# A change to a kernel

A Trainium2 kernel in raw Bass. Each change is traced through the code before it is run; then its result is given, and at the end why.

## The inputs

From the reference program:

~~~python
D_MODEL = 1024
BATCH = 1
SEQ = 512
DEPTH = 2
DEC_BATCH = 8
DEC_SEQ = 4
PAST_LEN = 4096
PAGE_SIZE = 128
MIX_WIDTH = D_MODEL
GROUP_WIDTH = MIX_WIDTH // 4
CONV_CH = GROUP_WIDTH
CONV_WIDTH = 31
POOL_CH = GROUP_WIDTH
POOL_WINDOWS = (2, 4, 8, 16)
POOL_GROUP = POOL_CH // len(POOL_WINDOWS)
POOL_BUF = max(POOL_WINDOWS) - 1
ATT_HEADS = 4
ATT_KV_HEADS = 2
ATT_GROUP = ATT_HEADS // ATT_KV_HEADS
HEAD_DIM = GROUP_WIDTH // ATT_HEADS
ATT_SCALE = HEAD_DIM ** -0.5
CMP_BLOCK = 32
CMP_STRIDE = 16
SEL_BLOCK = 64
SEL_TOPN = 16
WINDOW = 512
SEL_QBLOCK = 16
WIN_QBLOCK = 128
N_BUCKETS = 32
MAX_DISTANCE = 128
GDN_HEADS = 4
GDN_DK = GROUP_WIDTH // GDN_HEADS
GDN_DV = GROUP_WIDTH // GDN_HEADS
GDN_QKV = GDN_HEADS * (2 * GDN_DK + GDN_DV)
GDN_CONV = 4
GDN_CHUNK = 64
D_FF = 4 * D_MODEL
DN_ALPHA = (2 * DEPTH) ** 0.25
DN_BETA = (8 * DEPTH) ** -0.25
LN_EPS = 1e-5
NEG = -1e30
FORCE = 1e4
IN_WIDTH = sum(SPLITS)
F32 = jnp.float32
~~~

The reference program's inputs, by name, type and shape:

~~~text
x_prompt: float32 [1, 512, 1024]
x_sample: float32 [8, 4, 1024]
cache_nsa_kv: float32 [2, 320, 128, 4, 2, 64]
cache_win_kv: float32 [2, 8, 512, 2, 2, 64]
state_conv: float32 [2, 8, 30, 256]
state_pool: float32 [2, 8, 15, 256]
state_gdn_conv: float32 [2, 8, 3, 768]
state_gdn: float32 [2, 8, 4, 64, 64]
page_table: int32 [8, 32]
w_in: float32 [2, 1024, 2836]
conv_dw: float32 [2, 31, 256]
conv_dw_b: float32 [2, 256]
conv_ln_g: float32 [2, 256]
conv_ln_b: float32 [2, 256]
conv_pw: float32 [2, 256, 256]
pool_w: float32 [2, 4, 64, 64]
pool_scale: float32 [2, 256]
cmp_pe: float32 [2, 2, 32, 64]
cmp_w1: float32 [2, 2, 2048, 64]
cmp_w2: float32 [2, 2, 64, 64]
gdn_conv_w: float32 [2, 4, 768]
gdn_a_log: float32 [2, 4]
gdn_dt_bias: float32 [2, 4]
gdn_norm_g: float32 [2, 64]
w_out: float32 [2, 1024, 1024]
ln1_g: float32 [2, 1024]
ln1_b: float32 [2, 1024]
w_up: float32 [2, 1024, 4096]
w_down: float32 [2, 4096, 1024]
ln2_g: float32 [2, 1024]
ln2_b: float32 [2, 1024]
rel_bias: float32 [32, 4]
~~~

## The kernel

This version passes the check below. Parts that the changes do not touch are left out, as marked.

~~~python
from contextlib import ExitStack, contextmanager
import numpy as np
import concourse.bass as bass
from concourse import mybir
F32 = mybir.dt.float32
I32 = mybir.dt.int32
ALU = mybir.AluOpType
ACT = mybir.ActivationFunctionType
AX = mybir.AxisListType
ds = bass.ds
P = 128
DEPTH, D, SEQ, NB, NT = 2, 1024, 512, 8, 4
PAST, PAGE = 4096, 128
NS = NB * NT
TOK = SEQ + NS
HALF = TOK // 2
KT = D // P
QT = SEQ // P
HD, HEADS, KVH, GRP = 64, 4, 2, 2
# ... lines 20 to 24 left out
NPG = PAST // PAGE
# ... lines 26 to 28 left out
STRIP = 896
LINE = 1024
T_CONV, T_GLU, T_POOL, T_Q, T_KV, T_GDN, T_Z, T_MISC = 0, 2, 4, 6, 8, 14, 20, 22
N_IN = 23
M_GATE, M_A, M_B, M_W = 0, 32, 64, 96
# ... lines 34 to 65 left out
    sb = s // NT
# ... lines 67 to 117 left out
def stage(nc, label, *names):
# ... lines 119 to 126 left out
class Serial:
    def __init__(self, eng, own):
        self.eng, self.own, self.count = eng, own, {}
    def __call__(self, ins, signal=None):
        sem = self.own if signal is None else signal
# ... lines 132 to 142 left out
def build(nc, io, where):
    POOL.clear()
    with ExitStack() as top:
        def sb(name, shape, dt=F32, ctx=top):
            return ctx.enter_context(nc.sbuf_tensor(name, shape, dt))
        S = Named(dict(nc=nc, io=io, where=where, sb=sb))
        S.xT = sb("xT", [P, KT, TOK])
        S.yT = sb("yT", [P, KT, TOK])
        S.cst = sb("cst", [P, where["line"][0]])
        S.C = {k: S.cst[0:r, o:o + n] for k, (o, r, n) in where.items() if k not in ("line", "s_line")}
        S.sbias = sb("sbias", [P, 416])
        S.pages = sb("pages", [1, NB * NPG], I32)
        S.psum = top.enter_context(nc.psum_tensor("psum", [P, 8, 512], F32))
# ... lines 156 to 186 stand in the diff
    nc, io = S.nc, S.io
    with ExitStack() as c:
        xn = S.sb("xn", [P, QT + 1, D], ctx=c)
        with stage(nc, "in", "loaded", "turned", "copied") as (block, s):
            @block.sync
            def _(sp):
                sp.dma_start(S.cst[:, :], io.cst[:, 0:S.where["line"][0]]).then_inc(s.loaded, 16)
                sp.dma_start(S.pages[:, :], io.page_table.rearrange("(a b) j -> a (b j)", a=1)).then_inc(s.loaded, 16)
                sp.dma_start(xn[:, 0:QT, :], io.x_prompt.rearrange("a (q p) n -> p (a q) n", p=P)).then_inc(s.loaded, 16)
                sp.dma_start(xn[0:NS, QT, :], io.x_sample.rearrange("b t n -> (b t) n")).then_inc(s.loaded, 16)
# ... lines 197 to 208 left out
            def _(dve):
                for q in range(QT + 1):
                    n = P if q < QT else NS
                    dve.wait_ge(s.turned, q + 1)
                    src = S.psum[:, 2 * (q % 2):2 * (q % 2) + 2, :].rearrange("p b (k n) -> p (b k) n", n=P)
                    dve.tensor_copy(S.xT[:, :, q * P:q * P + n], src[:, :, 0:n]).then_inc(s.copied, 1)
def bias_tables(S, ctx):
    nc, io, sb = S.nc, S.io, S.sb
# ... lines 217 to 223 left out
    with stage(nc, "bias", "loaded", "mask", "spread", "product", "copied", "stored") as (block, s):
        @block.sync
        def _(sp):
            sp.dma_start(line[:, :], io.cst[0:33, w["line"][0]:w["line"][0] + LINE]).then_inc(s.loaded, 16)
            sp.dma_start(sline[:, :, :], io.cst[0:33, w["s_line"][0]:w["s_line"][0] + NT * 416]
                         .rearrange("p (t n) -> p t n", t=NT)).then_inc(s.loaded, 16)
            sp.dma_start(rel[0:32, :], io.rel_bias).then_inc(s.loaded, 16)
            sp.wait_ge(s.copied, 2 * HEADS)
            sp.dma_start(io.line_dram.rearrange("h p n -> p h n"), rows[:, :, :]).then_inc(s.stored, 16)
            sp.wait_ge(s.stored, 16)
# ... lines 234 to 254 left out
        def _(pe):
            pe.wait_ge(s.spread, 2 + NT)
            for h in range(HEADS):
                for j in range(2):
                    n = 2 * h + j
                    if n >= 4:
                        pe.wait_ge(s.copied, n - 3)
                    pe.matmul(S.psum[:, n % 4, :], relp[:, h, :], line[:, j * 512:(j + 1) * 512],
                              start=True, stop=True).then_inc(s.product, 1)
# ... lines 264 to 270 stand in the diff
    def taken_before(t):
        return sum(on_dve(i) == on_dve(t) for i in range(t))
    slots, per, load, n_dmas = weights
    n_groups = -(-n_tiles // per)
    names = [f"loaded{i}" for i in range(slots)]
    with stage(nc, label, "product", "taken_dve", "taken_act", "rect_dve", "rect_act", "beside", *names, *more_names) as (block, s):
# ... lines 277 to 283 stand in the diff
        @block.tensor
        def _(pe):
# ... lines 286 to 292 stand in the diff
                    pe.wait_ge(s.taken_dve if on_dve(t - 4) else s.taken_act, taken_before(t - 4) + 1)
                for k in range(kt):
                    w = lhsT(t, k)
                    for h in range(2):
                        last = pe.matmul(psum[0:w.shape[1], 2 * (t % 4) + h, 0:HALF], w,
                                         moving(k)[:, h * HALF:(h + 1) * HALF], start=(k == 0), stop=(k == kt - 1))
# ... lines 299 to 302 left out
        def _(dve):
            for t in filter(on_dve, range(n_tiles)):
                dve.wait_ge(s.product, t + 1)
                evac_dve(dve, t, tile_of(t), s).then_inc(s.taken_dve, 1)
            if "vector" in more:
                more["vector"](dve, s)
# ... lines 309 to 321 left out
            def _(pool):
                more["gpsimd"](pool, s)
def layer(ap, l):
    dims = " ".join(f"d{i}" for i in range(len(ap.shape) - 2))
    return ap[ds(l, 1)].rearrange(f"a b {dims} -> (a b) {dims}")
def project_in(S, l, ctx):
    nc, io, sb, psum, C = S.nc, S.io, S.sb, S.psum, S.C
    conv_st = sb("conv_st", [120, 2, 256], ctx=ctx)
    pool_st = sb("pool_st", [120, 256], ctx=ctx)
    ring = sb("w_ring", [P, 3, KT, 256], ctx=ctx)
# ... lines 332 to 339 stand in the diff
            pool.memset(S.poolw[:, :, :], 0.0).then_inc(s.zero, 1)
            pool.memset(u[:, :, 0:CW - 1], 0.0).then_inc(s.zero, 1)
            pool.memset(v[:, :, 0:PBUF], 0.0).then_inc(s.zero, 1)
        @block.sync
        def _(sp):
            sp.dma_start(S.vrow[0:CW, :], layer(io.conv_dw, l)).then_inc(s.loaded, 16)
            for i, a in enumerate((io.conv_dw_b, io.conv_ln_g, io.conv_ln_b, io.pool_scale)):
                sp.dma_start(S.vrow[CW + i:CW + i + 1, :], a[ds(l, 1)]).then_inc(s.loaded, 16)
# ... lines 348 to 353 stand in the diff
            for c in range(2):
                f = slice(c * P, c * P + P)
                pe.transpose(psum[:, c, 0:35], S.vrow[:, f], C["ident"][0:35, 0:35]).then_inc(s.turned, 1)
                pe.transpose(psum[:, 2 + c, 0:120], pool_st[:, f], C["ident"][0:120, 0:120]).then_inc(s.turned, 1)
                for h in range(2):
                    pe.transpose(psum[:, 4 + 2 * c + h, 0:120], conv_st[:, h, f], C["ident"][0:120, 0:120]).then_inc(s.turned, 1)
        @block.vector
        def _(dve):
            for c in range(2):
                dve.wait_ge(s.turned, 4 * c + 4)
                dve.tensor_copy(S.cols[:, c, :], psum[:, c, 0:35]).then_inc(s.copied, 1)
                dve.tensor_copy(vs[:, c, :, 0:PBUF], psum[:, 2 + c, 0:120].rearrange("p (b w) -> p b w", b=NB)).then_inc(s.copied, 1)
                for h in range(2):
                    dve.tensor_copy(us[:, c, 4 * h:4 * h + 4, 0:CW - 1],
                                    psum[:, 4 + 2 * c + h, 0:120].rearrange("p (b w) -> p b w", b=4)).then_inc(s.copied, 1)
        @block.scalar
        def _(act):
            act.wait_ge(s.zero, 2)
            act.dma_start(misc[:, :, M_GATE:M_GATE + 12], w_in[:, :, 1792:1804]).then_inc(s.w_loaded, 16)
            act.dma_start(misc[:, :, M_A:M_A + 4], w_in[:, :, 2828:2832]).then_inc(s.w_loaded, 16)
            act.dma_start(misc[:, :, M_B:M_B + 4], w_in[:, :, 2832:2836]).then_inc(s.w_loaded, 16)
            for g in range(4):
                r = 64 * (g % 2)
# ... lines 377 to 391 stand in the diff
        return ring[:, (t // 2) % 3, k, (t % 2) * P:(t % 2) * P + P]
    def dest(t):
        return S.HC[:, t, :] if t < 6 else S.HT[:, t - 6, :]
    def on_dve(t):
        return t in (T_CONV, T_GLU, T_POOL)
    def evac_act(act, t, src, s):
# ... lines 398 to 402 left out
    def evac_dve(dve, t, src, s):
# ... lines 404 to 408 left out
    more = {"vector": lambda dve, s: glu_and_taps(S, dve, s), "gpsimd": lambda pool, s: window_sums(S, pool, s), T_GLU + 1: sigmoid}
    def keep_window(act, sem):
        for b in range(NB):
            act.dma_start(layer(io.sample_win, l)[b, 0:512 - NT].rearrange("w c k d -> w (c k d)"),
# ... lines 413 to 419 stand in the diff
    _, values = S.nc.values_load_multi_w_load_instructions(where, engines=[engine], min_val=0, max_val=S.io.n_pool - 1,
                                                           skip_runtime_bounds_check_because="each DMA checks its own bounds")
    return values
def conv_buffers(S, ctx):
    sb = S.sb
    S.vrow = sb("vrow", [35, 256], ctx=ctx)
    S.cols = sb("cols", [P, 2, 35], ctx=ctx)
    S.u = sb("u", [P, 2, CW - 1 + SEQ], ctx=ctx)
    S.us = sb("us", [P, 2, NB, CW - 1 + NT], ctx=ctx)
    S.v = sb("v", [P, 2, PBUF + SEQ], ctx=ctx)
    S.vs = sb("vs", [P, 2, NB, PBUF + NT], ctx=ctx)
    S.poolw = sb("poolw", [P, 2, P], ctx=ctx)
    S.pw = sb("pw", [P, 2, 256], ctx=ctx)
    S.pack = sb("pack", [P, 2, 3 * 120], ctx=ctx)
    S.acc = sb("acc", [P, 2, TOK], ctx=ctx)
    S.sums = [sb(f"sum{w}", [P, 2, PBUF + SEQ], ctx=ctx) for w in (2, 4, 8, 16)]
    S.sums_s = [sb(f"sums{w}", [P, 2, NB, PBUF + NT], ctx=ctx) for w in (2, 4, 8, 16)]
    S.pd = sb("pd", [P, 2, TOK], ctx=ctx)
# ... lines 438 to 457 left out
def window_sums(S, pool, s):
    HC, v, vs, us, pack, pd, sums, sums_s, C = S.HC, S.v, S.vs, S.us, S.pack, S.pd, S.sums, S.sums_s, S.C
# ... lines 460 to 486 left out
def conv_and_pool(S, l, ctx):
    nc, io, sb, psum, C = S.nc, S.io, S.sb, S.psum, S.C
    u, v, pack, acc, pd, cols, poolw, pw = S.u, S.v, S.pack, S.acc, S.pd, S.cols, S.poolw, S.pw
    nat = sb("nat", [120, 5, 256], ctx=ctx)
# ... lines 491 to 498 stand in the diff
            for c in range(2):
                dve.tensor_tensor(halves(acc[:, c, :]), halves(acc[:, c, :]), psum[:, 6:8, 0:HALF], ALU.subtract).then_inc(s.centred, 1)
            dve.wait_ge(s.rstd, 1)
            for c in range(2):
                dve.wait_ge(s.centred, 2)
# ... lines 504 to 536 left out
        def _(act):
# ... lines 538 to 546 left out
            act.activation(halves(rstd[:, :]), psum[:, 6:8, 0:HALF], ACT.Ln, bias=C["eps"][:, 0:1]).then_inc(s.ln, 1)
            act.wait_ge(s.ln, 1)
            act.activation(rstd[:, :], rstd[:, :], ACT.Exp, scale=-0.5).then_inc(s.rstd, 1)
            for c in range(2):
                act.wait_ge(s.normed, c + 1)
# ... lines 552 to 557 stand in the diff
            for h in range(2):
                sp.dma_start(layer(io.sample_conv, l)[4 * h:4 * h + 4].rearrange("b w c -> (b w) c"), nat[:, 2 + h, :]).then_inc(s.stored, 16)
            sp.dma_start(layer(io.sample_pool, l).rearrange("b w c -> (b w) c"), nat[:, 4, :]).then_inc(s.stored, 16)
            sp.wait_ge(s.stored, 80)
def attention_buffers(S, ctx):
    sb = S.sb
    S.st_sel = sb("st_sel", [P, NPG, P], ctx=ctx)
    S.st_win = sb("st_win", [P, 4, P], ctx=ctx)
    S.vc = sb("vc_s", [P, 2, NB, P], ctx=ctx)
    S.kv_s = sb("kv_s", [NS, 6 * P], ctx=ctx)
    S.pt_cmp = sb("pt_cmp", [P, 2, P], ctx=ctx)
    S.pt_new = sb("pt_new", [NS, 2, P], ctx=ctx)
# ... lines 570 to 622 stand in the diff
    kvn, kc, vc = S.kvn, S.kc_p, S.vc_p
# ... lines 624 to 631 stand in the diff
        def _(pool):
            for c in range(2):
                for k in range(KVH):
                    for i in range(2):
                        pool.tensor_copy(tok[HD * i:HD * i + HD, c, k, :],
# ... lines 637 to 642 stand in the diff
                if q >= 2:
                    pe.wait_ge(s.copied_act, q - 1)
                    pe.wait_ge(s.copied_dve, q - 1)
                for c in range(6):
# ... lines 647 to 652 stand in the diff
                    for j in range(8):
                        last = pe.matmul(psum[:, 4 + c, 32 * k:32 * k + 32], S.W1[:, c, j, :], tok[:, c, k, j::8],
                                         start=(j == 0), stop=(j == 7))
                last.then_inc(s.summed, 1)
            pe.wait_ge(s.swish, 2)
# ... lines 658 to 660 left out
        def _(act):
# ... lines 662 to 665 left out
                act.copy(dst, psum[0:n, 2 * (q % 2), :]).then_inc(s.copied_act, 1)
# ... lines 667 to 672 stand in the diff
            act.wait_ge(s.copied_dve, QT + 1)
            act.activation(S.gates[:, 0:QT, :], S.misc_n[:, 0:QT, M_GATE:M_GATE + 12], ACT.Sigmoid).then_inc(s.gates, 1)
# ... lines 675 to 686 stand in the diff
                    dve.tensor_tensor(hc[HD * k:HD * k + HD, c, :], by_head(psum[0:HD, 4 + c, 0:64])[:, k, 0:31], hb[:, c, k, :],
                                      ALU.add).then_inc(s.added, 1)
            dve.wait_ge(s.second, 2)
            dve.tensor_copy(kc[:, :], psum[:, 6, 0:31]).then_inc(s.kept, 1)
            dve.tensor_copy(vc[:, :], psum[0:31, 7, 0:P]).then_inc(s.kept, 1)
# ... lines 692 to 702 left out
def sample_scores(S, l, ctx):
    nc, io, sb, psum, C = S.nc, S.io, S.sb, S.psum, S.C
    H = lambda t: S.HT[:, t - 6, :]
    S.q_rows = sb("q_rows", [P, P], ctx=ctx)
    S.st_cmp = sb("st_cmp", [P, 2, P], ctx=ctx)
    with stage(nc, "q", "zero", "placed") as (block, s):
        @block.vector
        def _(dve):
            dve.memset(S.q_rows[:, :], 0.0).then_inc(s.zero, 1)
            dve.wait_ge(s.zero, 1)
            rows = S.q_rows[:, :].rearrange("p (b k g t) -> p b k g t", b=NB, k=KVH, g=GRP)
            for k in range(KVH):
                r = slice(64 * k, 64 * k + 64)
                for g in range(GRP):
                    dve.tensor_copy(rows[r, :, k, g, :], H(T_Q + g)[r, SEQ:].rearrange("p (b t) -> p b t", b=NB)).then_inc(s.placed, 1)
    with ExitStack() as c:
# ... lines 719 to 722 left out
        kt = sb("kt", [P, 2, gp * P], ctx=c)
# ... lines 724 to 731 left out
        with stage(nc, "scores", *names) as (block, s):
            loaded = [s.loaded0, s.loaded1, s.loaded2, s.loaded3]
# ... lines 734 to 741 left out
            def _(sp):
                def sequence(b, first):
                    for g in range(NG):
                        if not first or g >= slots:
                            sp.wait_ge(s.turned, b * NG + (g - slots + 1))
                        if g % 2 == 0:
                            numbers = page_numbers(S, mybir.EngineType.SP, b, g * gp, 2 * gp)
                        for j in range(gp):
                            page = numbers[(g % 2) * gp + j]
# ... lines 751 to 761 left out
            def _(pe):
# ... lines 763 to 823 left out
                def sequence(b, before):
                    first = before is None
# ... lines 826 to 845 left out
            def _(act):
# ... lines 847 to 853 left out
                def sequence(b, before):
                    first = before is None
# ... lines 856 to 881 left out
            def _(dve):
# ... lines 883 to 890 left out
                def sequence(b, before):
                    first = before is None
# ... lines 893 to 926 left out
def sample_softmax(S, l, ctx):
    nc, io, sb, psum, C = S.nc, S.io, S.sb, S.psum, S.C
# ... lines 929 to 959 left out
        def _(act):
            act.wait_ge(s.maxed, 1)
            act.activation(pc[:, 4:4 + NCB], pc[:, 4:4 + NCB], ACT.Exp, bias=stat[:, 0, 0:1], accum_out=stat[:, 0, 1:2]).then_inc(s.exped, 1)
            act.wait_ge(s.c_turned, 2)
            for j in range(2):
                m = P - j
                act.copy(pt_cmp[0:m, j, :], psum[0:m, 3, j * P:j * P + P]).then_inc(s.pt_copied, 1)
# ... lines 967 to 982 left out
            dve.tensor_scalar(diag[:, 0, :], C["ident"], gate[:, 0:1], None, ALU.mult).then_inc(s.diag, 1)
# ... lines 984 to 1044 left out
                dve.tensor_scalar(diag[:, br, :], C["ident"], stat[:, br, 2:3], None, ALU.mult).then_inc(s.diag, 1)
# ... lines 1046 to 1063 left out
def attention_outputs(S, l, ctx):
    nc, io, sb, psum, C = S.nc, S.io, S.sb, S.psum, S.C
    H = lambda t: S.HT[:, t - 6, :]
    kvn, kc, vc = S.kvn, S.kc_p, S.vc_p
    strip = sb("strip", [P, HEADS, STRIP], ctx=ctx)
    half = NPG // 2
    vsel = sb("vsel", [P, 2, half, P], ctx=ctx)
# ... lines 1071 to 1073 left out
    N = len(units)
    sc = sb("sc", [P, 3, 512], ctx=ctx)
    pt = sb("pt", [P, 3, 512], ctx=ctx)
    nmax = sb("nmax", [P, N], ctx=ctx)
    esum = sb("esum", [P, N], ctx=ctx)
# ... lines 1079 to 1090 stand in the diff
                for h in range(2):
                    if not first:
                        sp.wait_ge(s.part, b * 2 + (h - 1))
# ... lines 1094 to 1104 stand in the diff
            with sp.Fori(0, NB - 1) as i:
                sequence(i + 1, False)
        @block.tensor
        def _(pe):
            def sample_third(n):
                part, third = n // 3, n % 3
# ... lines 1111 to 1113 left out
                if h == 0 and third == 0:
# ... lines 1115 to 1120 left out
                        pe.matmul(o, S.pt_cmp[0:m, j, cols], S.vc[0:m, j, b, :], start=False, stop=False)
                    pe.wait_ge(s.window, 16 * b + 16)
# ... lines 1123 to 1129 stand in the diff
                    last.then_inc(s.part, 1)
            def scores(n):
                i, h, br = units[n]
                r = slice(64 * (h // GRP), 64 * (h // GRP) + 64)
# ... lines 1134 to 1160 left out
                last.then_inc(s.pv, 1)
            for n in range(N + 2):
# ... lines 1163 to 1172 stand in the diff
                last = pe.transpose(psum[:, 7, 16 * b:16 * b + 16], o_s[:, b, :], C["ident"][0:16, 0:16])
            last.then_inc(s.s_turned, 1)
            for i in range(QT):
                for c in range(2):
                    last = pe.transpose(psum[:, (6, 0)[c], i * P:i * P + P], o[:, i, c * P:c * P + P], C["ident"])
            last.then_inc(s.o_turned, 1)
        @block.scalar
        def _(act):
# ... lines 1181 to 1193 stand in the diff
                    if m >= 3:
                        act.wait_ge(s.pv, m - 2)
# ... lines 1196 to 1202 stand in the diff
        @block.vector
        def _(dve):
            step = Serial(dve, s.step)
            dve.wait_ge(s.strip, 16)
            for n in range(N + 2):
                if n < N:
# ... lines 1209 to 1211 left out
                    bias = strip[:, h, x0:x0 + 481:16] if br == 0 else strip[:, h, x0:512]
# ... lines 1213 to 1243 left out
def gated_delta(S, l, ctx):
    nc, io, sb, psum, C = S.nc, S.io, S.sb, S.psum, S.C
    H = lambda t: S.HT[:, t - 6, :]
    ident = C["ident"]
# ... lines 1248 to 1251 left out
    after = [C["after"]] * QT + [C["s_after"]]
# ... lines 1253 to 1286 left out
            def _(pool):
                for j in range(6):
                    x = H(T_GDN + j)[:, SEQ:].rearrange("p (b t) -> p b t", b=NB)
                    pool.tensor_copy(us[:, j, :, GC - 1:], x).then_inc(s.packed, 1)
                    pool.tensor_copy(pack[:, j, :].rearrange("p (b t) -> p b t", b=NB), x[:, :, 1:]).then_inc(s.packed, 1)
# ... lines 1292 to 1496 left out
    with ExitStack() as c:
# ... lines 1498 to 1500 left out
        N = len(units)
# ... lines 1502 to 1544 left out
            def _(pool):
                for m, (v, q) in enumerate(units):
                    n = rows[q]
                    if m >= 2:
                        pool.wait_ge(s.y, m - 1)
                    pool.tensor_tensor(lm[0:n, m % 2, :, 0:n], DTs(lt, q), bc_mid(C[f"level{v}"][0:n, 0:n], HEADS), ALU.mult).then_inc(s.lm, 1)
# ... lines 1551 to 1580 left out
    vb = sb("vb", [NS, HEADS, NB, HD], ctx=ctx)
# ... lines 1582 to 1593 stand in the diff
                n = rows[q]
                if q >= 2:
                    pe.wait_ge(s.uv_copied, q - 1)
                    pe.wait_ge(s.wt_copied, q - 1)
# ... lines 1598 to 1602 left out
        def _(dve):
            for q in range(NQ):
                dve.wait_ge(s.uv, q + 1)
                dve.tensor_copy(uv(q), psum[0:rows[q], 2 * (q % 2), 0:256].rearrange("p (h d) -> p h d", h=HEADS)).then_inc(s.uv_copied, 1)
        @block.scalar
        def _(act):
            for q in range(NQ):
                act.wait_ge(s.uv, q + 1)
                src = psum[0:HD, 2 * (q % 2) + 1, :].rearrange("p (h m) -> p h m", h=HEADS)[:, :, 0:rows[q]]
                act.copy(wT[:, q, :, 0:rows[q]], src).then_inc(s.wt_copied, 1)
    names = ("ws", "vnew", "out", "o_copied", "kv", "fade", "state", "s_w", "s_own", "s_ws", "s_vnew", "s_vb", "s_fade", "s_out",
             "s_kv", "s_state", "s_o", "o_done", "stored", "squared", "rsum", "astep", "rr", "normed", "turned", "yt", "zero", "ystep")
    with stage(nc, "gscan", *names) as (block, s):
# ... lines 1616 to 1662 left out
        def _(pool):
            pool.memset(state[:, :, :], 0.0).then_inc(s.zero, 1)
# ... lines 1665 to 1733 left out
        def _(sp):
            sp.wait_ge(s.state, QT)
            sp.dma_start(layer(io.prompt_gdn, l)[0].rearrange("h k v -> k h v"), state[:, :, :]).then_inc(s.stored, 16)
            sp.wait_ge(s.s_state, HEADS)
# ... lines 1738 to 1754 stand in the diff
                for k in range(KT):
                    last = pe.matmul(psum[:, h, 0:HALF], C["mean_d"], xT[:, k, h * HALF:(h + 1) * HALF], start=(k == 0), stop=(k == KT - 1))
            last.then_inc(s.mean, 1)
            pe.wait_ge(s.loaded, 32)
            for k in range(KT):
# ... lines 1760 to 1776 left out
        def _(act):
# ... lines 1778 to 1786 left out
            act.wait_ge(s.copied, 1)
            for k in range(KT):
                act.wait_ge(s.normed, k + 1)
                act.activation(xT[:, k, :], xT[:, k, :], ACT.Identity, bias=col[:, k, 1:2], scale=col[:, k, 0:1]).then_inc(s.done, 1)
def add_residual(S):
# ... lines 1792 to 1805 stand in the diff
    w_up = layer(io.w_up, l).rearrange("(k p) n -> p k n", p=P)
# ... lines 1807 to 1814 stand in the diff
            def squared_dve(dve, t, src, s):
# ... lines 1816 to 1818 left out
            def squared_act(act, t, src, s):
                if t > 1:
                    act.wait_ge(s.taken_act, t // 2)
                act.activation(halves(pos[:, :]), src, ACT.Relu).then_inc(s.rect_act, 1)
# ... lines 1823 to 1834 stand in the diff
    with ExitStack() as c:
        y = S.sb("y_out", [P, QT + 1, D], ctx=c)
        with stage(nc, "y", "turned", "copied", "stored") as (block, s):
# ... lines 1838 to 1848 left out
            def _(dve):
                for q in range(QT + 1):
                    n = P if q < QT else NS
                    dve.wait_ge(s.turned, q + 1)
                    dve.tensor_copy(y[0:n, q, :].rearrange("p (b n) -> p b n", b=2),
                                    S.psum[0:n, 2 * (q % 4):2 * (q % 4) + 2, :]).then_inc(s.copied, 1)
            @block.sync
            def _(sp):
                for q in range(QT + 1):
                    sp.wait_ge(s.copied, q + 1)
                    dst = io.y_prompt[0, q * P:q * P + P, :] if q < QT else io.y_sample.rearrange("b t n -> (b t) n")
                    sp.dma_start(dst, y[0:P if q < QT else NS, q, :]).then_inc(s.stored, 16)
                sp.wait_ge(s.stored, 16 * (QT + 1))
# ... lines 1862 to 1873 left out
    io = Named(args)
# ... lines 1875 to 1886 left out
~~~

## The check

Each version is built for the chip and then run in the instruction-level simulator with its race detector on. The run must end, and the outputs must be finite and agree with the reference within bounds. A version can fail by a data race, a semaphore race, a deadlock, NaN or inf, wrong values, a read of memory that it has not written, or a refusal by the build. The simulator fills memory that was never written with NaN and refuses most reads of bytes that still belong to an earlier tile.

## Change 1, to the kernel above

~~~diff
--- before.py
+++ after.py
@@ -156,31 +156,31 @@
         load_inputs(S)
         with ExitStack() as c:
             bias_tables(S, c)
+        S.HT = sb("HT", [P, N_IN - 6, TOK])
+        S.misc_n = sb("misc_n", [P, QT + 1, M_W])
+        S.gates = sb("gates", [P, QT + 1, 12])
         with nc.Fori(0, DEPTH) as l:
-            with ExitStack() as mix:
-                S.HT = sb("HT", [P, N_IN - 6, TOK], ctx=mix)
-                S.misc_n = sb("misc_n", [P, QT + 1, M_W], ctx=mix)
-                S.gates = sb("gates", [P, QT + 1, 12], ctx=mix)
+            with ExitStack() as cmp:
+                compression_buffers(S, cmp)
                 with ExitStack() as c:
                     S.HC = sb("HC", [P, 6, TOK], ctx=c)
                     conv_buffers(S, c)
                     with ExitStack() as c2:
                         project_in(S, l, c2)
                     conv_and_pool(S, l, c)
-                with ExitStack() as att:
-                    attention_buffers(S, att)
-                    with ExitStack() as cmp:
-                        compression_weights(S, l, cmp)
-                        with ExitStack() as c:
-                            natural_keys(S, l, c)
-                        sample_scores(S, l, cmp)
-                        sample_softmax(S, l, cmp)
-                    attention_outputs(S, l, att)
+                attention_buffers(S, cmp)
                 with ExitStack() as c:
-                    gated_delta(S, l, c)
+                    natural_keys(S, l, c)
+                with ExitStack() as c:
+                    sample_scores(S, l, c)
+                    sample_softmax(S, l, c)
+                attention_outputs(S, l, cmp)
             with ExitStack() as c:
-                project_out(S, l, c)
+                gated_delta(S, l, c)
             with ExitStack() as c:
+                S.up_ring = sb("up_ring", [P, 3, KT, 256], ctx=c)
+                with ExitStack() as c2:
+                    project_out(S, l, c2)
                 feed_forward(S, l, c)
         store_outputs(S)
 def load_inputs(S):
@@ -264,7 +264,7 @@
             for t in range(NT):
                 last = pe.matmul(S.psum[:, 4, 0:416], rels[:, t, :], sline[:, t, :], start=(t == 0), stop=(t == NT - 1))
             last.then_inc(s.product, 1)
-def dense(S, label, weights, kt, moving, lhsT, n_tiles, evac_act, evac_dve, beside=None, on_dve=None, more_names=(), more={}):
+def dense(S, label, weights, kt, moving, lhsT, n_tiles, evac_act, evac_dve, beside=None, on_dve=None, more_names=(), more={}, ready=0):
     nc, psum = S.nc, S.psum
     if on_dve is None:
         on_dve = lambda t: evac_act is None or t % 2 == 0
@@ -277,7 +277,7 @@
         loaded = [s.table[n] for n in names]
         @block.sync
         def _(sp):
-            for g in range(n_groups):
+            for g in range(ready, n_groups):
                 if g >= slots:
                     sp.wait_ge(s.product, per * (g - slots + 1))
                 load(sp, g, g % slots, loaded[g % slots])
@@ -286,7 +286,7 @@
             arrived = [0] * slots
             for t in range(n_tiles):
                 g = t // per
-                if t % per == 0:
+                if t % per == 0 and g >= ready:
                     arrived[g % slots] += 16 * n_dmas(g)
                     pe.wait_ge(loaded[g % slots], arrived[g % slots])
                 if t >= 4:
@@ -332,8 +332,17 @@
     misc = sb("w_misc", [P, KT, M_W], ctx=ctx)
     w_in = layer(io.w_in, l).rearrange("(k p) n -> p k n", p=P)
     start = [0, 256, 512, 768, 1024, 1280, 1536, 1804, 2060, 2316, 2572]
+    def load(sp, g, slot, sem):
+        if g == 3:
+            for grp in range(GRP):
+                for kh in range(KVH):
+                    c = 768 + (kh * GRP + grp) * HD
+                    sp.dma_start(ring[:, slot, :, (grp * KVH + kh) * HD:(grp * KVH + kh + 1) * HD],
+                                 w_in[:, :, c:c + HD]).then_inc(sem, 16)
+        elif g < 11:
+            sp.dma_start(ring[:, slot, :, :], w_in[:, :, start[g]:start[g] + 256]).then_inc(sem, 16)
     u, us, v, vs = S.u, S.us, S.v, S.vs
-    with stage(nc, "prep", "zero", "w_loaded", "loaded", "linear", "turned", "copied") as (block, s):
+    with stage(nc, "prep", "first", "zero", "w_loaded", "loaded", "linear", "turned", "copied") as (block, s):
         @block.gpsimd
         def _(pool):
             pool.memset(misc[:, :, :], 0.0).then_inc(s.zero, 1)
@@ -348,6 +357,8 @@
             sp.dma_start(conv_st[:, :, :], layer(io.state_conv, l).rearrange("(h b) w c -> (b w) h c", h=2)).then_inc(s.loaded, 16)
             sp.dma_start(pool_st[:, :], layer(io.state_pool, l).rearrange("b w c -> (b w) c")).then_inc(s.loaded, 16)
             sp.dma_start(S.pw[:, :, :], layer(io.conv_pw, l).rearrange("(k p) n -> p k n", p=P)).then_inc(s.loaded, 16)
+            load(sp, 0, 0, s.first)
+            sp.wait_ge(s.first, 16)
         @block.tensor
         def _(pe):
             pe.wait_ge(s.loaded, 16 * 8)
@@ -377,15 +388,6 @@
                 act.dma_start(S.poolw[r:r + 64, g // 2, r:r + 64], layer(io.pool_w, l)[g]).then_inc(s.linear, 16)
             act.wait_ge(s.w_loaded, 48)
             act.wait_ge(s.linear, 64)
-    def load(sp, g, slot, sem):
-        if g == 3:
-            for grp in range(GRP):
-                for kh in range(KVH):
-                    c = 768 + (kh * GRP + grp) * HD
-                    sp.dma_start(ring[:, slot, :, (grp * KVH + kh) * HD:(grp * KVH + kh + 1) * HD],
-                                 w_in[:, :, c:c + HD]).then_inc(sem, 16)
-        elif g < 11:
-            sp.dma_start(ring[:, slot, :, :], w_in[:, :, start[g]:start[g] + 256]).then_inc(sem, 16)
     def lhsT(t, k):
         if t == T_MISC:
             return misc[:, k, :]
@@ -413,7 +415,7 @@
                           layer(io.cache_win_kv, l)[b, NT:].rearrange("w c k d -> w (c k d)")).then_inc(sem, 16)
         return NB
     dense(S, "proj", (3, 2, load, lambda g: 4 if g == 3 else (0 if g == 11 else 1)), KT, lambda k: S.xT[:, k, :],
-          lhsT, N_IN, evac_act, evac_dve, beside=keep_window, on_dve=on_dve, more=more,
+          lhsT, N_IN, evac_act, evac_dve, beside=keep_window, ready=1, on_dve=on_dve, more=more,
           more_names=("sigmoid", "placed", "taps", "moved", "packed", "psteps", "pooled"))
 def page_numbers(S, engine, b, first, n):
     where = S.pages[0:1, ds(b * NPG + first, n)]
@@ -491,8 +493,12 @@
     sq = sb("sq", [P, 2, TOK], ctx=ctx)
     rstd = sb("rstd", [P, TOK], ctx=ctx)
     names = ("turned", "copied", "stored", "mean", "centred", "squared", "var", "ln", "rstd", "normed", "swish", "linear",
-             "scaled", "pointwise", "out")
+             "scaled", "pointwise", "out", "zero", "misc", "cmp")
     with stage(nc, "conv", *names) as (block, s):
+        @block.gpsimd
+        def _(pool):
+            pool.memset(S.W2[:, :, :], 0.0).then_inc(s.zero, 1)
+            pool.memset(S.misc_n[:, QT, :], 0.0).then_inc(s.misc, 1)
         @block.vector
         def _(dve):
             dve.wait_ge(s.mean, 1)
@@ -552,6 +558,7 @@
                 act.activation(acc[:, c, :], acc[:, c, :], ACT.Silu, bias=cols[:, c, 33:34], scale=cols[:, c, 32:33]).then_inc(s.swish, 1)
         @block.sync
         def _(sp):
+            compression_loads(S, l, sp, s)
             sp.wait_ge(s.copied, 5)
             sp.dma_start(layer(io.prompt_conv, l)[0], nat[0:CW - 1, 0, :]).then_inc(s.stored, 16)
             sp.dma_start(layer(io.prompt_pool, l)[0], nat[0:PBUF, 1, :]).then_inc(s.stored, 16)
@@ -570,53 +577,24 @@
     S.kvn = sb("kvn", [P, QT, 6 * P], ctx=ctx)
     S.kc_p = sb("kc", [P, 31], ctx=ctx)
     S.vc_p = sb("vc", [31, P], ctx=ctx)
-def compression_weights(S, l, ctx):
-    nc, io, sb, psum, C = S.nc, S.io, S.sb, S.psum, S.C
+def compression_buffers(S, ctx):
+    sb = S.sb
     S.W1 = sb("W1", [P, 2, 8, P], ctx=ctx)
     S.W2 = sb("W2", [P, 2, P], ctx=ctx)
     S.pe_h = sb("pe_h", [P, 2], ctx=ctx)
-    pe_n = sb("pe_n", [32, P], ctx=ctx)
-    pe_t = sb("pe_t", [P, 2, 2, 8], ctx=ctx)
-    pe_b = sb("pe_b", [HD, 2], ctx=ctx)
-    with stage(nc, "cw", "misc", "zero", "first", "second", "pe", "turned", "copied", "product", "half", "out") as (block, s):
-        @block.vector
-        def _(dve):
-            dve.wait_ge(s.turned, 1)
-            dve.tensor_copy(pe_t[:, :, :, :].rearrange("p c h j -> p (c h j)"), psum[:, 0, 0:32]).then_inc(s.copied, 1)
-            dve.wait_ge(s.product, 1)
-            sums = psum[:, 1, 0:4].rearrange("p (c h) -> p c h", c=2)
-            dve.tensor_copy(pe_b[:, :], sums[HD:P, :, 1]).then_inc(s.half, 1)
-            dve.wait_ge(s.half, 1)
-            for k in range(KVH):
-                dve.tensor_tensor(S.pe_h[HD * k:HD * k + HD, :], sums[0:HD, :, 0], pe_b[:, :], ALU.add).then_inc(s.out, 1)
-        @block.gpsimd
-        def _(pool):
-            pool.memset(S.W2[:, :, :], 0.0).then_inc(s.zero, 1)
-            pool.memset(S.misc_n[:, QT, :], 0.0).then_inc(s.misc, 1)
-        @block.sync
-        def _(sp):
-            sp.dma_start(pe_n[:, :], layer(io.cmp_pe, l).rearrange("c (h j t) d -> (c h j) (t d)", h=2, j=8)).then_inc(s.pe, 16)
-            for c in range(2):
-                for h in range(2):
-                    src = layer(io.cmp_w1, l)[c, 1024 * h:1024 * h + 1024].rearrange("(j q) e -> q j e", q=P)
-                    sp.dma_start(S.W1[:, c, :, HD * h:HD * h + HD], src).then_inc(s.first, 16)
-            sp.wait_ge(s.zero, 1)
-            for c in range(2):
-                for k in range(KVH):
-                    r = slice(64 * k, 64 * k + 64)
-                    sp.dma_start(S.W2[r, c, r], layer(io.cmp_w2, l)[c]).then_inc(s.second, 16)
-            sp.wait_ge(s.second, 64)
-        @block.tensor
-        def _(pe):
-            pe.wait_ge(s.pe, 16)
-            pe.transpose(psum[:, 0, 0:32], pe_n[:, :], C["ident"][0:32, 0:32]).then_inc(s.turned, 1)
-            pe.wait_ge(s.copied, 1)
-            pe.wait_ge(s.first, 64)
-            for c in range(2):
-                for j in range(8):
-                    last = pe.matmul(psum[:, 1, 2 * c:2 * c + 2], S.W1[:, c, j, :], pe_t[:, c, :, j],
-                                     start=(j == 0), stop=(j == 7))
-            last.then_inc(s.product, 1)
+    S.pe_n = sb("pe_n", [32, P], ctx=ctx)
+def compression_loads(S, l, sp, s):
+    io = S.io
+    sp.dma_start(S.pe_n[:, :], layer(io.cmp_pe, l).rearrange("c (h j t) d -> (c h j) (t d)", h=2, j=8)).then_inc(s.cmp, 16)
+    for c in range(2):
+        for h in range(2):
+            src = layer(io.cmp_w1, l)[c, 1024 * h:1024 * h + 1024].rearrange("(j q) e -> q j e", q=P)
+            sp.dma_start(S.W1[:, c, :, HD * h:HD * h + HD], src).then_inc(s.cmp, 16)
+    sp.wait_ge(s.zero, 1)
+    for c in range(2):
+        for k in range(KVH):
+            r = slice(64 * k, 64 * k + 64)
+            sp.dma_start(S.W2[r, c, r], layer(io.cmp_w2, l)[c]).then_inc(s.cmp, 16)
 def natural_keys(S, l, ctx):
     nc, io, sb, psum, C = S.nc, S.io, S.sb, S.psum, S.C
     H = lambda t: S.HT[:, t - 6, :]
@@ -624,8 +602,10 @@
     tok = sb("tok", [P, 2, KVH, SEQ // 2], ctx=ctx)
     hb = sb("hb_p", [HD, 2, KVH, 31], ctx=ctx)
     hc = sb("hc", [P, 2, 31], ctx=ctx)
+    pe_t = sb("pe_t", [P, 2, 2, 8], ctx=ctx)
+    pe_b = sb("pe_b", [HD, 2], ctx=ctx)
     with stage(nc, "nat", "turned", "copied_act", "copied_dve", "gates", "stored", "paired", "summed",
-               "half", "added", "swish", "second", "kept") as (block, s):
+               "half", "added", "swish", "second", "kept", "pe_turned", "pe_copied", "pe_product", "pe_half", "pe_out") as (block, s):
         def by_head(ap):
             return ap.rearrange("p (k n) -> p k n", k=KVH)
         @block.gpsimd
@@ -637,6 +617,7 @@
                                          H(T_KV + c)[HD * k:HD * k + HD, i:SEQ:2]).then_inc(s.paired, 1)
         @block.tensor
         def _(pe):
+            pe.transpose(psum[:, 6, 0:32], S.pe_n[:, :], C["ident"][0:32, 0:32]).then_inc(s.pe_turned, 1)
             for q in range(QT + 1):
                 n = P if q < QT else NS
                 a = 2 * (q % 2)
@@ -647,6 +628,12 @@
                     pe.transpose(psum[0:n, a + c // 4, (c % 4) * P:(c % 4) * P + P], H(T_KV + c)[:, q * P:q * P + n], C["ident"])
                 pe.transpose(psum[0:n, a + 1, 2 * P:2 * P + M_W], H(T_MISC)[0:M_W, q * P:q * P + n],
                              C["ident"][0:M_W, 0:M_W]).then_inc(s.turned, 1)
+            pe.wait_ge(s.pe_copied, 1)
+            for c in range(2):
+                for j in range(8):
+                    last = pe.matmul(psum[:, 7, 2 * c:2 * c + 2], S.W1[:, c, j, :], pe_t[:, c, :, j],
+                                     start=(j == 0), stop=(j == 7))
+            last.then_inc(s.pe_product, 1)
             pe.wait_ge(s.paired, 8)
             for c in range(2):
                 for k in range(KVH):
@@ -667,6 +654,7 @@
             for c in range(2):
                 act.wait_ge(s.summed, c + 1)
                 act.copy(hb[:, c, :, :], by_head(psum[HD:P, 4 + c, 0:64])[:, :, 1:32]).then_inc(s.half, 1)
+            act.wait_ge(s.pe_out, 2)
             for c in range(2):
                 act.wait_ge(s.added, 2 * c + 2)
                 act.activation(hc[:, c, :], hc[:, c, :], ACT.Silu, bias=S.pe_h[:, c:c + 1]).then_inc(s.swish, 1)
@@ -675,12 +663,20 @@
             act.activation(S.gates[0:NS, QT, :], S.misc_n[0:NS, QT, M_GATE:M_GATE + 12], ACT.Sigmoid).then_inc(s.gates, 1)
         @block.vector
         def _(dve):
+            dve.wait_ge(s.pe_turned, 1)
+            dve.tensor_copy(pe_t[:, :, :, :].rearrange("p c h j -> p (c h j)"), psum[:, 6, 0:32]).then_inc(s.pe_copied, 1)
             for q in range(QT + 1):
                 n = P if q < QT else NS
                 dst = kvn[:, q, 512:768] if q < QT else S.kv_s[:, 512:768]
                 dve.wait_ge(s.turned, q + 1)
                 dve.tensor_copy(dst, psum[0:n, 2 * (q % 2) + 1, 0:256])
                 dve.tensor_copy(S.misc_n[0:n, q, :], psum[0:n, 2 * (q % 2) + 1, 256:256 + M_W]).then_inc(s.copied_dve, 1)
+            dve.wait_ge(s.pe_product, 1)
+            sums = psum[:, 7, 0:4].rearrange("p (c h) -> p c h", c=2)
+            dve.tensor_copy(pe_b[:, :], sums[HD:P, :, 1]).then_inc(s.pe_half, 1)
+            dve.wait_ge(s.pe_half, 1)
+            for k in range(KVH):
+                dve.tensor_tensor(S.pe_h[HD * k:HD * k + HD, :], sums[0:HD, :, 0], pe_b[:, :], ALU.add).then_inc(s.pe_out, 1)
             for c in range(2):
                 dve.wait_ge(s.half, c + 1)
                 for k in range(KVH):
@@ -1079,12 +1075,18 @@
     coef = sb("coef", [P, N], ctx=ctx)
     o = sb("o", [P, QT, 256], ctx=ctx)
     names = ("scored", "added", "step", "maxed", "exped", "turned", "pt_copied", "pv", "summed", "coef", "o_turned", "o_copied",
-             "strip", "pages0", "pages1", "window", "part", "s_copied", "s_turned", "placed")
+             "strip", "pages0", "pages1", "pages_act0", "pages_act1", "window", "part", "s_copied", "s_turned", "placed")
     with stage(nc, "att", *names) as (block, s):
-        pages = (s.pages0, s.pages1)
+        pages, pages_act = (s.pages0, s.pages1), (s.pages_act0, s.pages_act1)
+        by_sp = 12
+        lag = 3
         def width(n):
             i, h, br = units[n]
             return 31 if br == 0 else P * (i + 1)
+        def fetch(eng, kind, b, h, first_page, loaded):
+            for j, page in enumerate(page_numbers(S, kind, b, half * h + first_page, 4)):
+                src = layer(io.cache_nsa_kv, l)[ds(page, 1)].rearrange("a t c k d -> (a t) (c k d)")
+                eng.dma_start(vsel[:, h, first_page + j, :], src[:, 3 * P:4 * P]).then_inc(loaded, 16)
         @block.sync
         def _(sp):
             def sequence(b, first):
@@ -1094,11 +1096,8 @@
                     if h == 0:
                         src = layer(io.cache_win_kv, l)[ds(b, 1)].rearrange("a (j p) c k d -> p (a j) c (k d)", p=P)
                         sp.dma_start(vwin[:, :, :], src[:, :, 1, :]).then_inc(s.window, 16)
-                    for g in range(half // 8):
-                        numbers = page_numbers(S, mybir.EngineType.SP, b, half * h + 8 * g, 8)
-                        for j in range(8):
-                            src = layer(io.cache_nsa_kv, l)[ds(numbers[j], 1)].rearrange("a t c k d -> (a t) (c k d)")
-                            sp.dma_start(vsel[:, h, 8 * g + j, :], src[:, 3 * P:4 * P]).then_inc(pages[h], 16)
+                    for first_page in range(0, by_sp, 4):
+                        fetch(sp, mybir.EngineType.SP, b, h, first_page, pages[h])
             src = bass.AP(io.line_dram.tensor, 127, [[LINE - 1, P], [P * LINE, HEADS], [1, STRIP]])
             sp.dma_start(strip[:, :, :], src).then_inc(s.strip, 16)
             sequence(0, True)
@@ -1123,7 +1122,8 @@
                     for j in range(4):
                         pe.matmul(o, S.st_win[:, j, cols], vwin[:, j, :], start=False, stop=False)
                 if third == 0:
-                    pe.wait_ge(pages[h], 16 * half * (b + 1))
+                    pe.wait_ge(pages[h], 16 * by_sp * (b + 1))
+                    pe.wait_ge(pages_act[h], 16 * (half - by_sp) * (b + 1))
                 for t in range(half * third // 3, half * (third + 1) // 3):
                     last = pe.matmul(o, S.st_sel[:, half * h + t, cols], vsel[:, h, t, :], start=False, stop=(h == 1 and t == half - 1))
                 if third == 2:
@@ -1163,10 +1163,13 @@
                 if n < N:
                     scores(n)
                 if 1 <= n <= N:
-                    sample_third(n - 1)
+                    if n > lag:
+                        sample_third(n - 1 - lag)
                     turn(n - 1)
                 if n >= 2:
                     values(n - 2)
+            for n in range(N - lag, N):
+                sample_third(n)
             pe.wait_ge(s.summed, N)
             pe.wait_ge(s.s_copied, NB)
             for b in range(NB):
@@ -1181,13 +1184,21 @@
             def copy_out(b):
                 act.wait_ge(s.part, 2 * b + 2)
                 act.copy(o_s[:, b, :], psum[0:16, 6 + b % 2, 0:P]).then_inc(s.s_copied, 1)
+            def fetch_rest(part):
+                if part >= 2:
+                    act.wait_ge(s.part, part - 1)
+                fetch(act, mybir.EngineType.Activation, part // 2, part % 2, by_sp, pages_act[part % 2])
+            fetch_rest(0)
+            fetch_rest(1)
             for n in range(N + 1):
+                if n - lag + 1 in range(6, 6 * NB, 3):
+                    fetch_rest((n - lag + 1) // 3)
                 if n < N:
                     act.wait_ge(s.maxed, n + 1)
                     x = sc[:, n % 3, 0:width(n)]
                     act.activation(x, x, ACT.Exp, bias=nmax[:, n:n + 1], accum_out=esum[:, n:n + 1]).then_inc(s.exped, 1)
-                if n > 6 and n % 6 == 1:
-                    copy_out(n // 6 - 1)
+                if n - lag - 2 in range(6, 6 * NB, 6):
+                    copy_out((n - lag - 2) // 6 - 1)
                 if n >= 1:
                     m = n - 1
                     act.wait_ge(s.turned, m + 1)
@@ -1196,7 +1207,8 @@
                     w = 31 if width(m) == 31 else P
                     x = slice(0, P if w == 31 else width(m))
                     act.copy(pt[0:w, m % 3, x], psum[0:w, 2 + m % 2, x]).then_inc(s.pt_copied, 1)
-            copy_out(NB - 1)
+            for b in range((N - lag - 2) // 6, NB):
+                copy_out(b)
             act.wait_ge(s.o_turned, 1)
             for c in range(2):
                 act.copy(S.yT[:, 4 + c, 0:SEQ], psum[:, (6, 0)[c], :]).then_inc(s.o_copied, 1)
@@ -1582,12 +1594,14 @@
     rr = sb("rr", [P, NQ, HEADS], ctx=ctx)
     o = lambda q: nat[0:rows[q], q, 0:256].rearrange("p (h d) -> p h d", h=HEADS)
     uv = lambda q: nat[0:rows[q], q, 256:512].rearrange("p (h d) -> p h d", h=HEADS)
-    with stage(nc, "guv", "loaded", "uv", "uv_copied", "wt_copied") as (block, s):
+    with stage(nc, "guv", "w_out", "loaded", "uv", "uv_copied", "wt_copied") as (block, s):
         @block.sync
         def _(sp):
             for h in range(HEADS):
                 sp.dma_start(st_s[:, h, :, :], layer(io.state_gdn, l)[:, h].rearrange("b k v -> k b v")).then_inc(s.loaded, 16)
+            load_out(S, l, sp, 0, 0, s.w_out)
             sp.wait_ge(s.loaded, 64)
+            sp.wait_ge(s.w_out, 16)
         @block.tensor
         def _(pe):
             for q in range(NQ):
@@ -1738,17 +1752,20 @@
             for h in range(HEADS):
                 sp.dma_start(layer(io.sample_gdn, l)[:, h].rearrange("b k v -> k b v"), st_s[:, h, :, :]).then_inc(s.stored, 16)
             sp.wait_ge(s.stored, 80)
-def layer_norm(S, l, ctx, gain, bias, name):
+def layer_norm(S, l, ctx, gain, bias, name, preload=None):
     nc, sb, psum, C, xT = S.nc, S.sb, S.psum, S.C, S.xT
     row = sb(name + "_row", [2, D], ctx=ctx)
     col = sb(name + "_col", [P, KT, 2], ctx=ctx)
     sq = sb(name + "_sq", [P, KT, TOK], ctx=ctx)
     rstd = sb(name + "_rstd", [P, TOK], ctx=ctx)
-    with stage(nc, "ln", "loaded", "turned", "copied", "mean", "centred", "squared", "var", "ln", "rstd", "normed", "done") as (block, s):
+    with stage(nc, "ln", "next", "loaded", "turned", "copied", "mean", "centred", "squared", "var", "ln", "rstd", "normed", "done") as (block, s):
         @block.sync
         def _(sp):
             sp.dma_start(row[0:1, :], gain[ds(l, 1)]).then_inc(s.loaded, 16)
             sp.dma_start(row[1:2, :], bias[ds(l, 1)]).then_inc(s.loaded, 16)
+            if preload:
+                preload(sp, s.next)
+                sp.wait_ge(s.next, 16)
         @block.tensor
         def _(pe):
             for h in range(2):
@@ -1792,14 +1809,21 @@
     def evac(dve, t, src, s):
         return dve.scalar_tensor_tensor(halves(S.xT[:, t, :]), halves(S.xT[:, t, :]), ALPHA, src, ALU.mult, ALU.add)
     return evac
+def out_ring(S):
+    return S.HT[:, :, :].rearrange("p a b -> p (a b)")[:, 0:3 * KT * 256].rearrange("p (s k n) -> p s k n", s=3, k=KT)
+def load_out(S, l, sp, g, slot, sem):
+    w_out = layer(S.io.w_out, l).rearrange("(k p) n -> p k n", p=P)
+    sp.dma_start(out_ring(S)[:, slot, :, :], w_out[:, :, g * 256:g * 256 + 256]).then_inc(sem, 16)
 def project_out(S, l, ctx):
-    ring = S.sb("wo_ring", [P, 3, KT, 256], ctx=ctx)
-    w_out = layer(S.io.w_out, l).rearrange("(k p) n -> p k n", p=P)
+    ring = out_ring(S)
+    w_up = layer(S.io.w_up, l).rearrange("(k p) n -> p k n", p=P)
     def load(sp, g, slot, sem):
-        sp.dma_start(ring[:, slot, :, :], w_out[:, :, g * 256:g * 256 + 256]).then_inc(sem, 16)
+        load_out(S, l, sp, g, slot, sem)
+    def first_up(sp, sem):
+        sp.dma_start(S.up_ring[:, 0, :, :], w_up[:, :, 0:256]).then_inc(sem, 16)
     dense(S, "out", (3, 2, load, lambda g: 1), KT, lambda k: S.yT[:, k, :],
-          lambda t, k: ring[:, (t // 2) % 3, k, (t % 2) * P:(t % 2) * P + P], KT, None, add_residual(S))
-    layer_norm(S, l, ctx, S.io.ln1_g, S.io.ln1_b, "ln1")
+          lambda t, k: ring[:, (t // 2) % 3, k, (t % 2) * P:(t % 2) * P + P], KT, None, add_residual(S), ready=1)
+    layer_norm(S, l, ctx, S.io.ln1_g, S.io.ln1_b, "ln1", first_up)
 def feed_forward(S, l, ctx):
     sb, io, xT = S.sb, S.io, S.xT
     FT = DFF // P
@@ -1807,8 +1831,14 @@
     w_down = layer(io.w_down, l).rearrange("(k p) n -> p k n", p=P)
     with ExitStack() as c:
         f = sb("ff", [P, FT, TOK], ctx=c)
+        n = FT * P
+        ht, yt = (x[:, :, :].rearrange("p a b -> p (a b)") for x in (S.HT, S.yT))
+        down = [x.rearrange("p (k n) -> p k n", k=FT) for x in (ht[:, 0:n], ht[:, n:2 * n], yt[:, 0:n])]
+        def first_down(act, sem):
+            act.dma_start(down[0], w_down[:, :, 0:P]).then_inc(sem, 16)
+            return 1
         with ExitStack() as c2:
-            ring = sb("up_ring", [P, 3, KT, 256], ctx=c2)
+            ring = S.up_ring
             pos = sb("pos", [P, TOK], ctx=c2)
             def load_up(sp, g, slot, sem):
                 sp.dma_start(ring[:, slot, :, :], w_up[:, :, g * 256:g * 256 + 256]).then_inc(sem, 16)
@@ -1823,12 +1853,11 @@
                 act.wait_ge(s.rect_act, t // 2 + 1)
                 return act.activation(f[:, t, :], pos[:, :], ACT.Square)
             dense(S, "up", (3, 2, load_up, lambda g: 1), KT, lambda k: xT[:, k, :],
-                  lambda t, k: ring[:, (t // 2) % 3, k, (t % 2) * P:(t % 2) * P + P], FT, squared_act, squared_dve)
-        down = sb("down_ring", [P, 3, FT, P], ctx=c)
+                  lambda t, k: ring[:, (t // 2) % 3, k, (t % 2) * P:(t % 2) * P + P], FT, squared_act, squared_dve, beside=first_down, ready=1)
         def load_down(sp, g, slot, sem):
-            sp.dma_start(down[:, slot, :, :], w_down[:, :, g * P:g * P + P]).then_inc(sem, 16)
+            sp.dma_start(down[slot], w_down[:, :, g * P:g * P + P]).then_inc(sem, 16)
         dense(S, "down", (3, 1, load_down, lambda g: 1), FT, lambda k: f[:, k, :],
-              lambda t, k: down[:, t % 3, k, :], KT, None, add_residual(S))
+              lambda t, k: down[t % 3][:, k, :], KT, None, add_residual(S), ready=1)
     layer_norm(S, l, ctx, io.ln2_g, io.ln2_b, "ln2")
 def store_outputs(S):
     nc, io = S.nc, S.io
~~~

### Trace

1. Hunks in order.
 - Build: `HT`, `misc_n`, `gates` become permanent. `compression_buffers` opens per layer, `cw` disappears, and `up_ring` spans project_out and feed_forward.
 - `dense`: `ready` skips the load and wait of the first groups.
 - prep: `load` moves up; group 0 is loaded under `first`.
 - conv: Pool memsets `W2` and `misc_n[:, QT]`; SP runs `compression_loads` on semaphore `cmp`.
 - natural_keys: takes over the pe transpose and matmuls (banks 6, 7), plus `pe_h`.
 - att: page loads split 12 by SP and 4 by ACT; sample thirds lag by 3.
 - guv: `load_out` writes slot 0 over `HT`. layer_norm: `preload`. feed_forward: the down ring is laid over `HT` and `yT`.

2. `ready=1` in `dense`. For proj, g=0 sits in ring slot 0, and prep's `sp.wait_ge(s.first, 16)` holds until it lands. SP loads g=1, 2, then g=3 after product 2. PE at t=0 takes no wait. At t=2, g=1 gives arrived[1]=16. At t=6, g=3 goes to slot 0 with 4 DMAs, so arrived[0]=64 on a fresh `loaded0`, which g=0 never incremented. The counts match. For out, g=3 in slot 0 expects 16 and gets 16. For down, per=1 and g=3 goes to slot 0 with 16. All agree.

3. Do the overlays destroy live data? `out_ring` needs 3*8*256=6144 floats of 17*544=9248. Slot 0 is floats 0..2047, HT indices 0 to 3, which are T_Q and the first two T_KV tiles. guv loads it while gated_delta still runs, but the printed gdn code reads T_GDN (indices 8..13), and T_Z and T_MISC are 14..16. Slots 1 and 2 reach index 11 but load only in the out stage. The left-out gdn lines are not seen, yet q and kv belong to attention.

4. Down ring: n=4096. `ht[:, 0:4096]` and `ht[:, 4096:8192]` fit 9248; `yt[:, 0:4096]` fits 4352. `first_down` writes ht during up, after the out matmuls that read `out_ring`. `yT` slot 2 is written in the down stage, after out consumed it. The wait behind `beside` is left out, but the same hook already serves `keep_window` and takes a returned DMA count.

5. `up_ring` slot 0: `preload(sp, s.next)` and then `sp.wait_ge(s.next, 16)` cover it inside the ln stage. The second layer_norm passes no preload, so `if preload` skips it.

6. Space. In project_in the printed buffers, with 9736 new bytes for W1, W2, pe_h and pe_n, come to about 180 KB beside `cst`, whose width is not shown. A total cannot be formed, and nothing points at the roughly 208 KiB limit. feed_forward holds xT, yT, HT, up_ring, ff and pos, about 168 KB plus small buffers, with the separate down ring gone.

7. natural_keys PSUM. The transpose goes to bank 6 and DVE reads it before `pe_copied`. The half-sums go to bank 7 after that wait. The q loop uses banks 0 to 3 and the sums use 4 and 5. The second-stage matmuls reuse 6 and 7 only after `pe.wait_ge(s.swish, 2)`. ACT reaches swish after `act.wait_ge(s.pe_out, 2)`, which DVE gives after reading bank 7. No bank is shared at once. The final add has one PSUM input, which suits VectorE.

8. Deadlock in natural_keys? DVE first waits `pe_turned`, which is PE's first instruction. PE at q=4 needs copied_dve 3, which DVE gives without needing `pe_product`. PE then needs `pe_copied`, already given. DVE then waits `pe_product`, and PE issues it before `paired`. No cycle.

9. Who orders the compression data before natural_keys reads it? Removed waits: `pe.wait_ge(s.pe, 16)` before the transpose of pe_n, `pe.wait_ge(s.first, 64)` before the W1 matmuls, and `sp.wait_ge(s.second, 64)` for W2. Replacement: `compression_loads` issues 1 + 4 + 4 = 9 DMAs, each `.then_inc(s.cmp, 16)`, total 144. Its only wait is `sp.wait_ge(s.zero, 1)`, which orders Pool's memset before the W2 DMAs. The conv SP block then waits `s.copied` 5, stores, and ends with `sp.wait_ge(s.stored, 80)`. The name `cmp` is new, so unchanged left-out lines cannot wait on it, and no added line waits on `s.cmp`.

10. Could `stored` 80 stand in? It counts the five stores of `nat`. The Trainium skill's page "DMA: Bandwidth & Descriptors" says that completion is not FIFO per issuing engine, and that a later DMA reading what an earlier one wrote needs the earlier one's completion semaphore. The stores' semaphore therefore does not prove the nine loads complete. In natural_keys the first PE instruction is `pe.transpose(psum[:, 6, 0:32], S.pe_n[:, :], ...)` with no wait at all, and the matmuls read `S.W1` after `pe_copied` only. W2 is read after swish.

11. Could the stage boundary cover it? The body of `stage` is left out. Other printed stages wait explicitly for the DMAs they leave behind: `s.stored` 80, `s.first` 16, `s.next` 16, and `w_loaded` and `linear` in prep. An engine barrier waits for engines, while a DMA issued by SP finishes on its own. On the printed lines the DMA writes of pe_n, W1 and W2 are unordered with PE's reads. The `cmp` increments are also unordered with whatever resets that semaphore, but nothing waits on it.

12. att, SP and ACT split. Part k gets 12 pages on `pages[h]` and 4 on `pages_act[h]`; PE waits 192*(b+1) and 64*(b+1), which match. `units` is left out; if N is 48, ACT issues part 2 at n=8 after part 1, done by third 2 in PE iteration 6, while PE needs it at iteration 10. The last is part 15 at n=47, and PE reaches third 45 at iteration 49, in the tail loop.

13. `copy_out(0)` falls at n=11 and waits part 2, given by third 5 in iteration 9. `copy_out(6)` falls at n=47. The tail runs range(43//6, 8), so b=7. Eight copies, no gap, no cycle. The added page-number loads on ACT are unrolled 16 times; whether registers suffice is not shown.

14. Weighing. The missing wait of step 9 holds on every schedule for an ordering-based detector: it is met at the pe_n read in the first layer, even if the bytes would have landed in time. A semaphore complaint about `cmp` ranks second because no wait uses it. A register refusal is third, and a hidden wait on `cmp` in `stage` is the way to a pass. The forecast is a data race on pe_n, W1 or W2.

Verdict before the run: it fails with a data race (chance of passing: 12 in 100).

### Result

The version failed with a semaphore race.

~~~text
SemaphoreRace: Pool (I-1494) clears semaphore 117:stage_sem17 from 144 to 0 but is not ordered after these increments of it, which may then land after it:
  SP (I-1406) (incremented it to 16)
  SP (I-1411) (incremented it to 32)
  SP (I-1416) (incremented it to 48)
  SP (I-1421) (incremented it to 64)
  SP (I-1426) (incremented it to 80)
  SP (I-1432) (incremented it to 96)
  SP (I-1433) (incremented it to 112)
  SP (I-1438) (incremented it to 128)
~~~

## Trying a fix

Step 9 found this: `cmp` rises nine times to 144 and no engine waits on it. Pool's clear from 144 to 0 therefore stays unordered after SP's increments; the printed message lists 16 to 128. Conv's SP block has to wait for 144, which also orders the later reads.

~~~diff
--- before.py
+++ after.py
@@ -567,4 +567,5 @@
             sp.dma_start(layer(io.sample_pool, l).rearrange("b w c -> (b w) c"), nat[:, 4, :]).then_inc(s.stored, 16)
             sp.wait_ge(s.stored, 80)
+            sp.wait_ge(s.cmp, 144)
 def attention_buffers(S, ctx):
     sb = S.sb
~~~

One load of `pe_n`, four of `W1` and four of `W2` give 9 * 16 = 144, so the wait is reachable and counts every increment before the stage's clear. It adds no buffer and no cycle, since only `zero` stands before the loads. The remaining risk is a fault in later stages that this stop hid, chiefly the SP and ACT page split with its left-out lines, or the reuse of `HT`. A pass is likely. Chance of passing: 80 in 100.

The patched version passed the check.

The run confirms the wait on the full count of `cmp`; the patched version was not run on a chip. It cures the fault: SP cannot leave "conv" before all nine loads have landed. That Pool's clear and the first read in "nat" come after SP's last wait rests on the body of `stage`, which is left out; the pass agrees with it. The loads may still overlap that stage's work and give up only running past its end. The forecast's concern about the page split and the reuse of `HT` did not come true, but no run tested those hunks alone.

## Why change 1 failed

The deciding rule is the message's: a clear must be ordered after every earlier increment of its semaphore. Before the change, `pe.wait_ge(s.pe, 16)`, `pe.wait_ge(s.first, 64)` and `sp.wait_ge(s.second, 64)` in stage "cw" gave that order and held back the reads. On a chip, stale reads of `S.pe_n`, or increments landing after the clear, would be possible without the wait.

The trace in hindsight. Steps 9 to 11 found the missing wait, its count of 144 and the increments "unordered with whatever resets that semaphore". Step 14 then ranked this second: "A semaphore complaint about `cmp` ranks second because no wait uses it." That assumed that a semaphore race needs a wait. The absence of any wait is what leaves the clear unordered, and the run met that clear before it reported any race on the data. The printed code hinted at it: in stages such as "prep", "cw" and "guv" some engine waits for the full count of each DMA semaphore within the stage, SP for `s.second` and `s.w_out`, PE for `s.pe` and the `s.loaded` of "prep".

Step 12 has a slip: with N taken as 48, `sample_third(45)` runs in the loop after iteration 49, not at it. The order it argued still holds. The counts of steps 2, 9 and 13 recount correctly. The unordered reads of `S.pe_n`, `S.W1` and `S.W2` come from the same omission; the wait in the patched version covers them.

To carry over. When a stage issues DMAs, moved there or new, check that a wait for the full count of each of their semaphores is ordered before that semaphore is cleared. If none is and the data is read only in a later stage, expect the clear to be met before that read.
